# A change to a kernel

A Trainium2 kernel in Tile for eight cores. Each change is traced through the code before it is run; then its result is given, and at the end why.

## The inputs

From the reference program:

~~~python
D_MODEL = 2048
BATCH = 1
SEQ = 256
DEPTH = 1
HEAD_DIM = 128
MOBA_HEADS = D_MODEL // (2 * HEAD_DIM)
MOBA_BLOCK = 256
MOBA_TOPK = 3
MOBA_Q_CHUNK = 64
DIFF_HEADS = D_MODEL // (4 * HEAD_DIM)
DIFF_V_DIM = 2 * HEAD_DIM
DIFF_Q_BLOCK = 128
ROT_DIM = HEAD_DIM // 4
ROPE_THETA = 500000.0
D_FF = 4 * D_MODEL
PLE_DIM = 256
NORM_EPS = 1e-6
MOBA_WIDTH = MOBA_HEADS * HEAD_DIM
DIFF_QK_WIDTH = DIFF_HEADS * 2 * HEAD_DIM
DIFF_V_WIDTH = DIFF_HEADS * DIFF_V_DIM
IN_WIDTH = 3 * MOBA_WIDTH + 2 * DIFF_QK_WIDTH + DIFF_V_WIDTH + 2 * D_MODEL
kernel_name = "hybrid_moba_diffattn_gated_block"
F32 = jnp.float32
_drawn_inputs = setup_float32
def setup_float32(seed: int = 0) -> dict:
    key = jax.random.key(0)
    ks = jax.random.split(key, 24)
    n = lambda k_, shape, s: jax.random.normal(k_, shape, F32) * s
    gain = lambda k_, dim: 1.0 + 0.02 * jax.random.normal(k_, (DEPTH, dim), F32)
    return {
        "x": n(ks[0], (BATCH, SEQ, D_MODEL), 1.0),
        "p": n(ks[1], (DEPTH, BATCH, SEQ, PLE_DIM), 1.0),
        "w_in": n(ks[2], (DEPTH, D_MODEL, IN_WIDTH), D_MODEL ** -0.5),
        "w_br_moba": n(ks[3], (DEPTH, MOBA_WIDTH, D_MODEL), MOBA_WIDTH ** -0.5),
        "w_br_diff": n(ks[4], (DEPTH, DIFF_V_WIDTH, D_MODEL), DIFF_V_WIDTH ** -0.5),
        "w_out": n(ks[5], (DEPTH, D_MODEL, D_MODEL), D_MODEL ** -0.5),
        "lambda_q1": n(ks[6], (DEPTH, HEAD_DIM), 0.1),
        "lambda_k1": n(ks[7], (DEPTH, HEAD_DIM), 0.1),
        "lambda_q2": n(ks[8], (DEPTH, HEAD_DIM), 0.1),
        "lambda_k2": n(ks[9], (DEPTH, HEAD_DIM), 0.1),
        "diff_subln_g": gain(ks[10], DIFF_V_DIM),
        "g_mix_pre": gain(ks[11], D_MODEL),
        "g_mix_post": gain(ks[12], D_MODEL),
        "w_up": n(ks[13], (DEPTH, D_MODEL, D_FF), D_MODEL ** -0.5),
        "w_down": n(ks[14], (DEPTH, D_FF, D_MODEL), D_FF ** -0.5),
        "g_mlp_pre": gain(ks[15], D_MODEL),
        "g_mlp_post": gain(ks[16], D_MODEL),
        "w_ple_proj": n(ks[17], (DEPTH, PLE_DIM, D_MODEL), PLE_DIM ** -0.5),
        "w_ple_gate": n(ks[18], (DEPTH, D_MODEL, D_MODEL), D_MODEL ** -0.5),
        "g_ple_pre": gain(ks[19], D_MODEL),
        "g_ple_post": gain(ks[20], D_MODEL),
    }
def setup_float32(seed=0):
    import zlib
    import numpy as np
    out = dict(_drawn_inputs(seed))
    spreads = {}
    factors = {'diff_subln_g': 4.232,
     'g_mix_post': 4.345,
     'g_mlp_pre': 13.602,
     'g_mlp_post': 19.779,
     'g_ple_pre': 34.001,
     'g_ple_post': 26.587}
    for name, (base, spread) in spreads.items():
        noise = np.random.default_rng([zlib.crc32(name.encode()), seed]).standard_normal(out[name].shape)
        drawn = base * np.exp(spread * noise) if base else spread * noise
        out[name] = __import__('jax').numpy.asarray(drawn.astype(out[name].dtype))
    for name, factor in factors.items():
        out[name] = (out[name] * factor).astype(out[name].dtype)
    return out
def setup_inputs():
    return {k: jnp.asarray(v).astype(jnp.bfloat16) for k, v in setup_float32(0).items()}
~~~

## The kernel

This version passes the check below.

~~~python
import numpy as np
import ml_dtypes
import concourse.bass as bass
from concourse import mybir
F32 = mybir.dt.float32
BF = mybir.dt.bfloat16
ALU = mybir.AluOpType
ACTF = mybir.ActivationFunctionType
AX = mybir.AxisListType
D = 2048
NF = (64, 32)
NQ = (1, 2)
NS = (1, 2)
EPS = 1e-6
LAMBDA_INIT = 0.8 - 0.6
SCALE = 128 ** -0.5
CORES = ("core_a", "core_b", "hbm")
def input_shard_spec():
    return {
        "w_br_moba": (None, None, CORES),
        "w_br_diff": (None, None, CORES),
        "w_out": (None, None, CORES),
        "w_up": (None, None, CORES),
        "w_down": (None, CORES, None),
        "w_ple_proj": (None, None, CORES),
        "w_ple_gate": (None, None, CORES),
    }
def _consts():
    half = 16
    inv = 1.0 / (500000.0 ** (np.arange(half, dtype=np.float32) * 2.0 / 32))
    ang = np.arange(256, dtype=np.float32)[:, None] * inv[None, :]
    cs = np.stack([np.cos(ang), np.sin(ang)], axis=1).reshape(2, 128, 2, half)
    f = np.zeros((128, 64 + 128 + 16), np.float32)
    f[:, 0:64] = cs.transpose(1, 0, 2, 3).reshape(128, 64)
    p = np.arange(128)
    f[:, 64:192] = (p[:, None] % 16 == p[None, :] % 16).astype(np.float32) / D
    f[:, 192:208] = (p[:, None] % 16 == np.arange(16)[None, :]).astype(np.float32) / D
    b = np.zeros((128, 256), np.float32)
    b[:, 0:128] = np.eye(128)
    b[:, 128:256] = np.where(p[None, :] <= p[:, None], 0.0, -1e30)
    m = np.zeros((8, 128, 4), np.float32)
    for r in range(8):
        d = 1.0 if r >= 4 else 0.0
        m[r, :] = [d, 1 - d, d * EPS + (1 - d), d / 256.0]
    return f, b.astype(ml_dtypes.bfloat16), m
def kernel(tc, ins, outs):
    nc = tc.nc
    cf, cb, cm = _consts()
    cf_d = nc.inline_tensor(cf, name="cst_f")
    cb_d = nc.inline_tensor(cb, name="cst_b")
    cm_d = nc.inline_tensor(cm, name="cst_m")
    x, out = ins["x"][0], outs[0][0]
    groups = [list(range(8))]
    with (
        tc.sbuf_pool(name="w", bufs=1) as wp,
        tc.sbuf_pool(name="s", bufs=1) as sp,
        tc.psum_pool(name="ps", bufs=5) as pmm,
        tc.psum_pool(name="pt", bufs=3) as ptp,
    ):
        def mm_tile(shape, dt=F32):
            return pmm.tile(shape, dt, tag="mm", name="mm")
        def tp_tile(shape, dt=F32):
            return ptp.tile(shape, dt, tag="tp", name="tp")
        def st(name, shape, dt=F32):
            return sp.tile(shape, dt, name=name)
        recv, rffs, rfs = {}, [], []
        for h in range(2):
            recv["o", h] = st(f"ro{h}", [128, 8, 2, 128], BF)
            for j in range(2):
                recv["m", h, j] = st(f"rm{h}{j}", [128, 8, 128], BF)
            recv["mo", h] = st(f"rmo{h}", [128, 256], BF)
            recv["mss", h] = st(f"rms{h}", [128, 1])
            recv["u2", h] = st(f"ru2{h}", [128, 8, 2, 8, 16], BF)
            rffs.append(rff := st(f"rff{h}", [128, 8, 256], BF))
            if h == 0:
                recv["ff", h], recv["fg", h] = rff[0:96], rff[96:128]
            else:
                recv["ffa", h], recv["ffb", h] = rff[0:64], rff[64:96]
                for i in range(2):
                    recv["fg", h, i] = st(f"rfg{h}{i}", [128, 256], BF)
            for j in range(2):
                for q in range(NQ[h]):
                    recv["u3", h, j, q] = st(f"ru3{h}{j}{q}", [128, 8, 16, 8 // NQ[h]], BF)
            recv["r", h] = st(f"rr{h}", [1, 8, 16])
            recv["hc", h] = st(f"rhc{h}", [128, 256], BF)
            recv["ss", h] = st(f"rss{h}", [128, 8, NS[h]])
            rfs.append(rf := st(f"rf{h}", [128, 8, 256], BF))
            n = NF[h]
            for j in range(128 // n):
                recv["f", h, j] = rf[j * n:(j + 1) * n]
        keys = list(recv)
        flow = []
        ev = {}
        def after(i, other):
            tc.add_manual_dep(
                i.ins, other.ins.name,
                mybir.DependencyInfo(mybir.DependencyClass.Sync, mybir.DependencyReason.DATA),
                reason="keep the DMA queues short for the exchanges")
        def load(out, in_, depth=None, ev_=None):
            i = nc.sync.dma_start(out=out, in_=in_)
            if depth is not None and len(flow) >= depth:
                after(i, flow[-depth])
            if ev_ is not None:
                after(i, ev_)
            flow.append(i)
        def kview(name):
            return ins[name][0].rearrange("(k p) f -> p k f", p=128)
        cbt = st("cbt", [128, 256], BF)
        ident, maskb = cbt[:, 0:128], cbt[:, 128:256]
        gl = st("gl", [16, 128], BF)
        gl2 = st("gl2", [6, 128], BF)
        cft = st("cft", [128, 208])
        bones, bsel = cft[:, 64:192], cft[:, 192:208]
        xa = [wp.tile([128, D], BF, name=f"x{h}", tag=f"x{h}") for h in range(2)]
        for h in range(2):
            nc.scalar.dma_start(out=xa[h][:, 0:1024], in_=x[h * 128:(h + 1) * 128, 0:1024])
            if h == 0:
                nc.scalar.dma_start(out=cbt[:], in_=cb_d[:, :])
                nc.scalar.dma_start(out=gl[:], in_=ins["g_mix_pre"][0].rearrange("(k p) -> k p", p=128))
        pid = nc.sync.partition_id()
        base = nc.sync.snap(pid * 256 + (pid // 4) * 2048, min_val=0, max_val=3072 + 768)
        nc.gpsimd.dma_start(out=gl2[0:2, :], in_=ins["diff_subln_g"][0].rearrange("(k p) -> k p", p=128))
        for i, n in enumerate(["lambda_q1", "lambda_k1", "lambda_q2", "lambda_k2"]):
            nc.gpsimd.dma_start(out=gl2[2 + i:3 + i, :], in_=ins[n][0:1, :])
        win = kview("w_in")
        wqkv = wp.tile([128, 16, 768], BF, name="wqkv", tag="wqkv")
        for k0, k1 in ((0, 2), (2, 4), (4, 8), (8, 12), (12, 14), (14, 16)):
            for s in range(2):
                load(wqkv[:, k0:k1, s * 256:(s + 1) * 256], win[:, k0:k1, bass.ds(base + s * 1024, 256)])
            if k0 == 4:
                for h in range(2):
                    load(xa[h][:, 1024:2048], x[h * 128:(h + 1) * 128, 1024:2048])
            if k0 == 8:
                load(cft[:], cf_d[:, :])
        cmt = st("cmt", [128, 4])
        load(cmt[:], cm_d[bass.ds(pid, 1), :, :].rearrange("a p f -> (a p) f"))
        m_, m1_, mb_, ms_ = (cmt[:, i:i + 1] for i in range(4))
        for k0, k1 in ((0, 8), (8, 16)):
            load(wqkv[:, k0:k1, 512:768], win[:, k0:k1, bass.ds(base + 2048, 256)])
        wg = wp.tile([128, 16, 512], BF, name="wg", tag="wg")
        for kc in range(2):
            for s in range(2):
                load(wg[:, kc * 8:kc * 8 + 8, s * 256:(s + 1) * 256],
                     win[:, kc * 8:kc * 8 + 8, bass.ds(pid * 256 + (6144 + s * 2048), 256)])
        xs = [st(f"xs{h}", [128, 256], BF) for h in range(2)]
        gt = {n: st(n, [128, 256], BF) for n in ["g_mix_post", "g_mlp_pre", "g_mlp_post", "g_ple_pre", "g_ple_post"]}
        pt = st("pt", [128, 2, 256], BF)
        wpp = wp.tile([128, 2, 256], BF, name="wpp")
        def load_gain(n, ev_=None):
            load(gt[n][:], ins[n][0].rearrange("(c f) -> c f", c=8).unsqueeze(1).broadcast_to([8, 16, 256]), ev_=ev_)
        wbr = wp.tile([128, 2, 8, 256], BF, name="wbr", tag="wbr")
        for i, n in enumerate(["w_br_moba", "w_br_diff"]):
            load(wbr[:, i], kview(n))
        for h in range(2):
            load(xs[h][:], x[bass.ds(pid * 16 + h * 128, 16), :].rearrange("t (c f) -> c t f", c=8))
        for n in ["g_mix_post", "g_mlp_pre"]:
            load_gain(n)
        ET = mybir.EngineType
        with (
            tc.collective(replica_groups=groups, shared_outs=[recv[k][:] for k in keys], sems=len(keys)) as cc,
            tc.manual_schedule(engines={ET.PE, ET.Activation, ET.DVE, ET.Pool, ET.SP}),
        ):
            sem = dict(zip(keys, cc.sems))
            def send(key, src, **pattern):
                inc = cc.remote_dma_broadcast_einops(recv[key][:], src, remote_sem=sem[key], **pattern)
                cc.wait_inc(sem[key], inc, acquire=[recv[key][:]])
            nc.scalar.preload_act_table_set("natural_log_exp_and_others")
            warm = sp.tile([128, 512], BF, name="warm", tag="gT0")
            nc.vector.memset(warm[:], 1.0)
            wps = mm_tile([128, 512])
            for i in range(5):
                nc.tensor.matmul(wps[:], warm[:, 0:128], warm[:], start=True, stop=True)
            ones = st("ones", [128, 128])
            nc.vector.memset(ones[:], 1.0)
            eps_t = st("eps_t", [128, 1])
            nc.vector.memset(eps_t[:], EPS)
            mh = st("mh", [128, 16])
            nc.vector.memset(mh[:], -0.5)
            coef = st("coef", [128, 2, 2])
            nc.vector.memset(coef[:, 0, 0:1], 1.0)
            glT = st("glT", [128, 16])
            def gain_T():
                glp = tp_tile([128, 16], BF)
                nc.tensor.transpose(glp[:], gl[:], ident[0:16, 0:16])
                nc.vector.tensor_copy(out=glT[:], in_=glp[:])
            def rsqrt(dst, src, bias, scale, power=-0.5):
                nc.scalar.activation(dst, src, ACTF.Ln, bias=bias, scale=scale)
                return nc.scalar.activation(dst, dst, ACTF.Exp, scale=power)
            xT = [wp.tile([128, 16, 128], BF, name=f"xT{h}") for h in range(2)]
            ss0 = st("ss0", [128, 2, 2])
            r0 = st("r0", [128, 3, 2])
            rstd0, rq, rh = ([r0[:, i, h:h + 1] for h in range(2)] for i in range(3))
            def rpow(dst, src):
                nc.vector.tensor_scalar(dst, src, EPS, None, ALU.add)
                nc.gpsimd.tensor_tensor(out=dst, in0=dst, in1=mh[0:dst.shape[0], 0:dst.shape[1]], op=ALU.pow)
            def x_T(h, b):
                ta = tp_tile([128, 5, 128], BF)
                tb = mm_tile([128, 3, 128], BF)
                for k in range(8):
                    kk = b * 8 + k
                    nc.tensor.transpose(ta[:, k] if k < 5 else tb[:, k - 5], xa[h][:, kk * 128:(kk + 1) * 128], ident)
                nc.vector.tensor_tensor(
                    out=xT[h][:, b * 8:b * 8 + 5], in0=ta[:],
                    in1=glT[:, b * 8:b * 8 + 5].unsqueeze(2).broadcast_to([128, 5, 128]), op=ALU.mult)
                for k in range(3):
                    kk = b * 8 + 5 + k
                    nc.scalar.activation(xT[h][:, kk], tb[:, k], ACTF.Copy, scale=glT[:, kk:kk + 1])
            def x_sq(h, b):
                if h * b:
                    xb = xa[h][:, 1024:2048]
                    sq = wp.tile([128, 1024], BF, name="sqy", tag="wup1")
                    nc.vector.scalar_tensor_tensor(sq[:], xb, 1.0, xb, ALU.mult, ALU.mult, accum_out=ss0[:, b, h:h + 1])
                    return
                sq = wp.tile([128, D], BF, name="sqx", tag="wo")
                nc.scalar.activation(sq[:, 0:1024], xa[h][:, b * 1024:(b + 1) * 1024], ACTF.Square, accum_out=ss0[:, b, h:h + 1])
            def x_rstd():
                r = r0[:, 0]
                nc.vector.tensor_tensor(out=r, in0=ss0[:, 0], in1=ss0[:, 1], op=ALU.add)
                rsqrt(r, r, eps_t[:], 1.0 / D)
                nc.vector.tensor_scalar(r0[:, 1], r, SCALE, None, ALU.mult)
                nc.vector.tensor_scalar(r0[:, 2], r, 0.5, None, ALU.mult)
            tab = []
            def rope_table(h, eng):
                cs = cft[:, h * 32:h * 32 + 32].rearrange("p (s f) -> p s f", s=2)
                t = st(f"tab{h}", [128, 2, 4, 16])
                for s in range(2):
                    eng.tensor_scalar(t[:, s, 0:2], cs[:, s:s + 1].broadcast_to([128, 2, 16]), rq[h], None, ALU.mult)
                    eng.tensor_scalar(t[:, s, 2:4], cs[:, s:s + 1].broadcast_to([128, 2, 16]), rstd0[h], None, ALU.mult)
                tab.append(t)
            glT2 = st("glT2", [128, 6])
            pr = st("pr", [128, 2])
            def lambdas():
                glp2 = tp_tile([128, 6], BF)
                nc.tensor.transpose(glp2[:], gl2[:], ident[0:6, 0:6])
                nc.vector.tensor_copy(out=glT2[:], in_=glp2[:])
                nc.vector.tensor_tensor(out=pr[:], in0=glT2[:, 2:6:2], in1=glT2[:, 3:6:2], op=ALU.mult)
            def branch_coefficients():
                lp = tp_tile([128, 2])
                nc.tensor.matmul(lp[:], ones[:], pr[:], start=True, stop=True)
                le = st("le", [128, 2])
                nc.scalar.activation(le[:], lp[:], ACTF.Exp)
                lam = st("lam", [128, 1])
                nc.gpsimd.tensor_tensor(out=lam[:], in0=le[:, 0:1], in1=le[:, 1:2], op=ALU.subtract)
                nc.gpsimd.tensor_scalar(lam[:], lam[:], LAMBDA_INIT, None, ALU.add)
                mlam = st("mlam", [128, 1])
                nc.gpsimd.tensor_tensor(out=mlam[:], in0=lam[:], in1=m_, op=ALU.mult)
                nc.gpsimd.tensor_copy(out=coef[:, 0, 1:2], in_=m_)
                nc.gpsimd.tensor_scalar(coef[:, 1, 0:1], mlam[:], -1.0, None, ALU.mult)
                nc.gpsimd.tensor_tensor(out=coef[:, 1, 1:2], in0=m1_, in1=mlam[:], op=ALU.subtract)
                geff = st("geff", [128, 2])
                nc.gpsimd.tensor_scalar(geff[:], glT2[:, 0:2], 1.0 - LAMBDA_INIT, -1.0, ALU.mult, ALU.add)
                nc.gpsimd.tensor_scalar(geff[:], geff[:], m_, 1.0, ALU.mult, ALU.add)
                onesm = st("onesm", [128, 128], BF)
                nc.gpsimd.tensor_scalar(onesm[:], ones[:], ms_, None, ALU.mult)
                return geff, onesm
            gain_T()
            x_T(0, 0)
            x_T(1, 0)
            pq = [mm_tile([128, 512]) for h in range(2)]
            def qk_proj(h, k):
                nc.tensor.matmul(pq[h][:], xT[h][:, k], wqkv[:, k, 0:512], start=k == 0, stop=k == 15)
            for h in range(2):
                x_sq(h, 0)
            for h in range(2):
                for k in range(4):
                    qk_proj(h, k)
            for k in range(4, 8):
                for h in range(2):
                    qk_proj(h, k)
                if k == 4:
                    lambdas()
                if k in (5, 6):
                    x_T(k - 5, 1)
            for k in range(8, 16):
                for h in range(2):
                    qk_proj(h, k)
                if k == 8:
                    for h in range(2):
                        x_sq(h, 1)
                    x_rstd()
                    rope_table(0, nc.vector)
                    rope_table(1, nc.gpsimd)
                if k == 12:
                    geff, onesm = branch_coefficients()
            qks, qkT = [], []
            def rope(h):
                qk = sp.tile([128, 4, 128], BF, name="qk", tag="qk", bufs=2)
                x12 = pq[h][:].rearrange("p (j d) -> p j d", j=4)[:, :, 0:32].rearrange("p j (a f) -> p j a f", a=2)
                tc_ = st(f"tc{h}", [128, 4, 2, 16])
                ts_ = st(f"ts{h}", [128, 4, 2, 16])
                nc.vector.tensor_tensor(out=tc_[:], in0=x12, in1=tab[h][:, 0].unsqueeze(2).broadcast_to([128, 4, 2, 16]), op=ALU.mult)
                nc.vector.tensor_tensor(out=ts_[:], in0=x12, in1=tab[h][:, 1].unsqueeze(2).broadcast_to([128, 4, 2, 16]), op=ALU.mult)
                pqv = pq[h][:].rearrange("p (j d) -> p j d", j=4)[:, :, 32:128]
                nc.scalar.activation(qk[:, 0:2, 32:128], pqv[:, 0:2], ACTF.Copy, scale=rq[h])
                nc.scalar.activation(qk[:, 2:4, 32:128], pqv[:, 2:4], ACTF.Copy, scale=rstd0[h])
                nc.vector.tensor_tensor(out=qk[:, :, 0:16], in0=tc_[:, :, 0], in1=ts_[:, :, 1], op=ALU.subtract)
                nc.vector.tensor_tensor(out=qk[:, :, 16:32], in0=tc_[:, :, 1], in1=ts_[:, :, 0], op=ALU.add)
                qks.append(qk)
            qtp = {}
            def qk_T_pe(h):
                tp = qtp[h] = tp_tile([128, 4, 128], BF)
                for j in range(4):
                    nc.tensor.transpose(tp[:, j], qks[h][:, j], ident)
            def qk_T(h):
                qk_T_pe(h)
                qk_T_evac(h)
            def qk_T_evac(h):
                tp = qtp[h]
                qT = st(f"qkT{h}", [128, 4, 128], BF)
                nc.vector.tensor_copy(out=qT[:], in_=tp[:])
                qkT.append(qT)
            pr_, l, at, v = [], [], [], [None, None]
            def scores(h):
                sc = tp_tile([128, 2, 256])
                for j in range(2):
                    for kt in range(h + 1):
                        last = kt == h
                        nc.tensor.matmul(sc[:, j, kt * 128:(kt + 1) * 128], qkT[h][:, j], qkT[kt][:, 2 + j], start=True, stop=not last)
                        if last:
                            nc.tensor.matmul(sc[:, j, kt * 128:(kt + 1) * 128], ident, maskb, start=False, stop=True)
                return sc
            def row_max(h, sc):
                nm = st(f"nm{h}", [128, 2])
                nc.vector.tensor_reduce(nm[:], sc[:, :, 0:(h + 1) * 128], AX.X, ALU.max, negate=True)
                pr_.append(st(f"pr{h}", [128, 2, 256], BF))
                l.append(st(f"l{h}", [128, 2]))
                return nm
            def exp_scores(h, sc, nm, j):
                nk = (h + 1) * 128
                nc.scalar.activation(pr_[h][:, j, 0:nk], sc[:, j, 0:nk], ACTF.Exp, bias=nm[:, j:j + 1], accum_out=l[h][:, j:j + 1])
            def softmax(h, sc):
                nm = row_max(h, sc)
                for j in range(2):
                    exp_scores(h, sc, nm, j)
            def diag(h):
                rl = st(f"rl{h}", [128, 2])
                nc.vector.reciprocal(rl[:], l[h][:])
                wc = st(f"wc{h}", [128, 2, 2])
                nc.vector.tensor_tensor(out=wc[:], in0=coef[:], in1=rl[:].unsqueeze(2).broadcast_to([128, 2, 2]), op=ALU.mult)
                dg = sp.tile([128, 2, 2, 128], BF, name="dg", tag="dg")
                for i in range(2):
                    nc.vector.tensor_scalar(dg[:, i, 0], ident, wc[:, i, 0:1], None, ALU.mult)
                    nc.scalar.activation(dg[:, i, 1], ident, ACTF.Copy, scale=wc[:, i, 1:2])
                return dg
            def weights_T(h, dg):
                a = st(f"at{h}", [128, 2, 2, 128], BF)
                for kt in range(h + 1):
                    ap_ = tp_tile([128, 2, 128])
                    for i in range(2):
                        nc.tensor.matmul(ap_[:].rearrange("p a b -> p (a b)"), pr_[h][:, i, kt * 128:(kt + 1) * 128], dg[:, i].rearrange("p a b -> p (a b)"), start=i == 0, stop=i == 1)
                    if kt == 0:
                        nc.vector.tensor_copy(out=a[:, kt], in_=ap_[:])
                    else:
                        nc.scalar.copy(a[:, kt], ap_[:])
                at.append(a)
            pv = [mm_tile([128, 256]) for h in range(2)]
            def v_proj(h, k0, k1):
                for k in range(k0, k1):
                    nc.tensor.matmul(pv[h][:], xT[h][:, k], wqkv[:, k, 512:768], start=k == 0, stop=k == 15)
            def v_evac(h):
                v[h] = st(f"v{h}", [128, 256], BF)
                nc.scalar.activation(v[h][:], pv[h][:], ACTF.Copy, scale=rstd0[h])
            def head_out(h):
                po = tp_tile([128, 2, 128])
                for j in range(2):
                    for kt in range(h + 1):
                        nc.tensor.matmul(po[:, j], v[kt][:, j * 128:(j + 1) * 128], at[h][:, kt, j], start=kt == 0, stop=kt == h)
                so = st(f"so{h}", [128, 2, 128], BF)
                nc.scalar.activation(so[:], po[:], ACTF.Square)
                return po, so
            pss = {}
            def head_ss(h, so):
                pss[h] = tp_tile([128, 128])
                for j in range(2):
                    nc.tensor.matmul(pss[h][:], onesm[:], so[:, j], start=j == 0, stop=j == 1)
            def head_rstd(h):
                rb = sp.tile([128, 128], F32, name=f"rb{h}", tag=f"tc{h}")
                rsqrt(rb[:], pss[h][:], mb_, 1.0)
                return rb
            def head_norm(h, po, rb):
                ot = st(f"ot{h}", [128, 2, 128], BF)
                for j in range(2):
                    ev["o", h] = nc.vector.scalar_tensor_tensor(ot[:, j], po[:, j], geff[:, j:j + 1], rb[:], ALU.mult, ALU.mult)
                send(("o", h), ot[:], repeat="R p j t -> S p R j t")
            pgs = [mm_tile([128, 512]) for h in range(2)]
            def gate_proj(h, k0, k1):
                for k in range(k0, k1):
                    nc.tensor.matmul(pgs[h][:], xT[h][:, k], wg[:, k], start=k == 0, stop=k == 15)
            gT = []
            ths = {}
            def gate_sig(h):
                ths[h] = sp.tile([128, 4, 128], BF, name="th", tag="th", bufs=2)
                nc.scalar.activation(ths[h][:].rearrange("p a b -> p (a b)"), pgs[h][:], ACTF.Tanh, scale=rh[h])
            def gate_T(h):
                tp = tp_tile([128, 4, 128], BF)
                for j in range(4):
                    nc.tensor.transpose(tp[:, j], ths[h][:, j], ident)
                g_ = st(f"gT{h}", [128, 4, 128], BF)
                nc.vector.tensor_scalar(g_[:], tp[:], 0.5, 0.5, ALU.mult, ALU.add)
                gT.append(g_)
            pys, tas = {}, {}
            def branches(h, j):
                py = pys[h, j] = mm_tile([128, 2, 128])
                o = recv["o", h]
                for i in range(2):
                    for k in range(8):
                        nc.tensor.matmul(py[:, i], wbr[:, i, k, j * 128:(j + 1) * 128], o[:, i * 4 + k // 2, k % 2], start=k == 0, stop=k == 7)
            def mix(h, j):
                if j == 0:
                    tas[h] = (st(f"mx{h}", [128, 2, 128], BF), wp.tile([128, 2, 2, 128], F32, name="ta", tag="x0"))
                mx, ta = tas[h]
                g = gT[h][:].rearrange("p (i j) t -> p j i t", i=2)
                nc.vector.tensor_tensor(out=ta[:, j], in0=pys[h, j][:], in1=g[:, j], op=ALU.mult)
                ev["m", h] = nc.vector.tensor_tensor(out=mx[:, j], in0=ta[:, j, 0], in1=ta[:, j, 1], op=ALU.add)
                send(("m", h, j), mx[:, j], repeat="R p t -> S p R t")
            wo = wp.tile([128, 16, 256], BF, name="wo", tag="wo")
            wup = [wp.tile([128, 16, 256], BF, name=f"wup{q}", tag=f"wup{q}") for q in range(4)]
            def load_up(q, kcs, key):
                for kc in kcs:
                    load(wup[q][:, kc * 4:kc * 4 + 4], kview("w_up")[:, kc * 4:kc * 4 + 4, q * 256:(q + 1) * 256], None, ev[key])
            rope(0)
            rope(1)
            v_proj(0, 0, 8)
            qk_T(0)
            v_proj(1, 0, 3)
            sc0 = scores(0)
            qk_T_pe(1)
            softmax(0, sc0)
            qk_T_evac(1)
            v_proj(1, 3, 8)
            sc1 = scores(1)
            v_proj(0, 8, 16)
            v_proj(1, 8, 12)
            dg = diag(0)
            v_evac(0)
            weights_T(0, dg)
            nm1 = row_max(1, sc1)
            v_proj(1, 12, 16)
            po0, so0 = head_out(0)
            for j in range(2):
                exp_scores(1, sc1, nm1, j)
            v_evac(1)
            gate_proj(0, 0, 2)
            head_ss(0, so0)
            rb0 = head_rstd(0)
            dg = diag(1)
            nc.scalar.preload_act_table_set("exp_and_others")
            head_norm(0, po0, rb0)
            gate_proj(0, 2, 9)
            weights_T(1, dg)
            gate_proj(0, 9, 12)
            for kc in range(2):
                load(wo[:, kc * 8:kc * 8 + 8], kview("w_out")[:, kc * 8:kc * 8 + 8], ev_=ev["o", 0])
            load_gain("g_ple_pre", ev["o", 0])
            load(pt[:], ins["p"][0, 0].rearrange("(h t) f -> t h f", h=2), ev_=ev["o", 0])
            load(wpp[:], kview("w_ple_proj"), ev_=ev["o", 0])
            po1, so1 = head_out(1)
            gate_proj(0, 12, 14)
            head_ss(1, so1)
            gate_proj(0, 14, 16)
            gate_sig(0)
            branches(0, 0)
            gate_proj(1, 0, 1)
            gate_T(0)
            branches(0, 1)
            gate_proj(1, 1, 2)
            nc.scalar.preload_act_table_set("natural_log_exp_and_others")
            rb1 = head_rstd(1)
            nc.scalar.preload_act_table_set("exp_and_others")
            mix(0, 0)
            mix(0, 1)
            head_norm(1, po1, rb1)
            load_up(0, range(3), ("m", 0))
            gate_proj(1, 2, 10)
            ph = []
            pTs = {}
            def ple_T(h):
                tp = tp_tile([128, 2, 128], BF)
                for k in range(2):
                    nc.tensor.transpose(tp[:, k], pt[:, h, k * 128:(k + 1) * 128], ident)
                pT = st(f"pT{h}", [128, 2, 128], BF)
                nc.vector.tensor_copy(out=pT[:], in_=tp[:])
                pTs[h] = pT
            def ple_proj(h):
                pT = pTs[h]
                pp = tp_tile([128, 256])
                for k in range(2):
                    nc.tensor.matmul(pp[:], pT[:, k], wpp[:, k], start=k == 0, stop=k == 1)
                t = st(f"ph{h}", [128, 256])
                nc.scalar.activation(t[:], pp[:], ACTF.Copy, scale=0.5)
                ph.append(t)
            xg2 = []
            for h in range(2):
                t = sp.tile([128, 2, 2, 128], BF, name=f"xg{h}", tag=f"at{h}")[:, 0]
                nc.gpsimd.tensor_tensor(out=t.rearrange("p a b -> p (a b)"), in0=xs[h][:], in1=gt["g_mlp_pre"][:], op=ALU.mult)
                xg2.append(t)
            def sumsq(name, src, scale=1.0):
                sq = sp.tile([128, 256], BF, name="sqj", tag="sqj", bufs=2)
                ss = st(name, [128, 1])
                nc.scalar.activation(sq[:], src, ACTF.Square, scale=scale, accum_out=ss[:])
                return ss
            def rnorm(name, ss, power=-0.5, pool=False):
                pb = tp_tile([128, 1])
                nc.tensor.matmul(pb[:], bones, ss, start=True, stop=True)
                r = st(name, [128, 1])
                if pool:
                    rpow(r[:], pb[:])
                else:
                    rsqrt(r[:], pb[:], eps_t[:], 1.0, power)
                return r
            def send_u2(h):
                a, b = nab[h]
                mix_norm_d(h)
                dr = drs[h]
                tp = tp_tile([128, 2, 128])
                for j in range(2):
                    nc.tensor.matmul(tp[:, j], xg2[h][:, j], ident, start=True, stop=False)
                    nc.tensor.matmul(tp[:, j], b[:, j], dr, start=False, stop=True)
                uT = sp.tile([128, 2, 128], BF, name=f"u2T{h}", tag=f"ot{h}")[:].rearrange("p j (c t) -> p j c t", c=8)
                ev["u2", h] = nc.vector.tensor_copy(out=uT, in_=tp[:].rearrange("p j (c t) -> p j c t", c=8))
                send(("u2", h), uT, repeat="R p j c t -> S p R j c t")
            h1, hg4, r2sq, h2, s2 = [], [], [], {}, []
            pos = {}
            def out_proj(h):
                po = pos[h] = mm_tile([128, 256])
                for j in range(2):
                    for r in range(8):
                        nc.tensor.matmul(po[:], recv["m", h, j][:, r], wo[:, 2 * r + j], start=j + r == 0, stop=j + r == 8)
            def out_send(h):
                po = pos[h]
                mo = st(f"mo{h}", [128, 256], BF)
                sq = sp.tile([128, 256], BF, name="sqj", tag="sqj", bufs=2)
                ss = st(f"ss1{h}", [128, 1])
                ev["mo", h] = nc.scalar.activation(sq[:], po[:], ACTF.Square, accum_out=ss[:])
                nc.vector.tensor_copy(out=mo[:], in_=po[:])
                send(("mss", h), ss[:], rearrange="R (S t) f -> S (R t) f")
                send(("mo", h), mo[:], rearrange="R (S t) f -> S (R t) f")
            nab, us, r1s = {}, {}, {}
            drs = {}
            def mix_norm_d(h):
                dr = drs[h] = sp.tile([128, 2, 2, 128], BF, name="dg", tag="dg")[:, 0, 0]
                nc.vector.tensor_scalar(dr, ident, r1s[h][:], None, ALU.mult)
            def mix_norm_ab(h):
                mo = recv["mo", h]
                a = sp.tile([128, 256], F32, name=f"na{h}", tag="na", bufs=2)
                b = sp.tile([128, 2, 128], BF, name="nu", tag="nu", bufs=2)
                nc.vector.tensor_tensor(out=a[:], in0=mo[:], in1=gt["g_mix_post"][:], op=ALU.mult)
                nc.vector.tensor_tensor(out=b[:].rearrange("p a b -> p (a b)"), in0=a[:], in1=gt["g_mlp_pre"][:], op=ALU.mult)
                nab[h] = (a, b)
            def mix_norm_a(h):
                r1s[h] = rnorm(f"r1{h}", recv["mss", h][:], pool=h == 0)
            def mix_norm_c(h):
                send_u2(h)
            def mix_norm_h(h):
                a, b = nab[h]
                r1 = r1s[h]
                hh = sp.tile([128, 256], F32, name=f"h1{h}", tag=f"gT{h}")
                nc.vector.scalar_tensor_tensor(hh[:], a[:], r1[:], xs[h][:], ALU.mult, ALU.add)
                h1.append(hh)
                s2.append(sumsq(f"s2{h}", hh[:]))
            def mix_norm_rest(h):
                r2sq.append(rnorm(f"r2{h}", s2[h][:], -1.0))
                t = sp.tile([128, 2, 256], BF, name=f"hg{h}", tag=f"pr{h}")[:, 0]
                nc.vector.tensor_tensor(out=t, in0=h1[h][:], in1=gt["g_ple_pre"][:], op=ALU.mult)
                hg4.append(t)
            out_proj(0)
            out_send(0)
            load_up(0, range(3, 4), ("mo", 0))
            load_up(1, range(0, 2), ("mo", 0))
            gate_proj(1, 10, 16)
            gate_sig(1)
            nc.scalar.preload_act_table_set("natural_log_exp_and_others")
            mix_norm_a(0)
            mix_norm_ab(0)
            branches(1, 0)
            mix_norm_c(0)
            load_up(1, range(2, 3), ("u2", 0))
            gate_T(1)
            for h in range(2):
                ple_T(h)
            branches(1, 1)
            mix(1, 0)
            mix(1, 1)
            load_up(1, range(3, 4), ("m", 1))
            load_up(2, range(4), ("m", 1))
            mix_norm_h(0)
            for h in range(2):
                ple_proj(h)
            wdnA = wp.tile([128, 6, D], BF, name="wdnA", tag="wqkv")
            wdnB = wp.tile([128, 2, D], BF, name="wdnB", tag="wbr")
            wdn = [wdnA[:, f] if f < 6 else wdnB[:, f - 6] for f in range(8)]
            wpg = wp.tile([128, 16, 256], BF, name="wpg", tag="wg")
            aT = [st(f"aT{h}", [128, 8, 128], BF) for h in range(2)]
            pzs = {}
            def up(h, b, f):
                if f == 0:
                    pzs[h, b] = mm_tile([128, 4, 128])
                ff = b * 4 + f
                for k in range(16):
                    nc.tensor.matmul(pzs[h, b][:, f].rearrange("p (r t) -> p r t", r=8), wup[ff // 2][:, k, (ff % 2) * 128:(ff % 2) * 128 + 128], recv["u2", h][:, :, k % 2, k // 2], start=k == 0, stop=k == 15)
            def relu2(h, b):
                pz = pzs[h, b]
                rz = sp.tile([128, 4, 128], BF, name="rz", tag="rz", bufs=2)
                nc.scalar.activation(rz[:], pz[:], ACTF.Relu)
                nc.vector.tensor_tensor(out=aT[h][:, b * 4:b * 4 + 4], in0=pz[:], in1=rz[:], op=ALU.mult)
            fo = [wp.tile([128, 4, 512], BF, name=f"fo{h}", tag=f"x{h}") for h in range(2)]
            pds = {}
            def down(h, n, f0=0, f1=8):
                if f0 == 0:
                    pds[h, n] = mm_tile([128, 512])
                for f in range(f0, f1):
                    nc.tensor.matmul(pds[h, n][:], aT[h][:, f], wdn[f][:, n * 512:(n + 1) * 512], start=f == 0, stop=f == 7)
            def down_last(h, between=None):
                for i in range(2):
                    if i and between:
                        between()
                    n = 1 + h * i
                    for q in range(n):
                        pd = mm_tile([128, 256 // n])
                        lo = 1536 + i * 256 + q * 128
                        for f in range(8):
                            nc.tensor.matmul(pd[:], aT[h][:, f], wdn[f][:, lo:lo + 256 // n], start=f == 0, stop=f == 7)
                        dst = fo[h][:, 3, lo - 1536:lo - 1536 + 256 // n]
                        if i + q == n:
                            nc.vector.tensor_copy(out=dst, in_=pd[:])
                        else:
                            nc.scalar.copy(dst, pd[:])
                    if h:
                        send(("fg", h, i), fo[h][:, 3, i * 256:i * 256 + 256], rearrange="R (S t) f -> S (R t) f")
                if h == 0:
                    send(("fg", h), fo[h][:, 3], rearrange="R (S t) (c f) -> S (c t) R f", sizes={"c": 2})
            def down_out(h, n):
                pd = pds[h, n]
                if n % 2:
                    nc.vector.tensor_copy(out=fo[h][:, n], in_=pd[:])
                else:
                    nc.scalar.copy(fo[h][:, n], pd[:])
                if h:
                    if n == 1:
                        send(("ffa", h), fo[h][:, 0:2].rearrange("p n f -> p (n f)"), rearrange="R (S t) (c f) -> S (c t) R f", sizes={"c": 4})
                    if n == 2:
                        send(("ffb", h), fo[h][:, 2], rearrange="R (S t) (c f) -> S (c t) R f", sizes={"c": 2})
                elif n == 2:
                    send(("ff", h), fo[h][:, 0:3].rearrange("p n f -> p (n f)"), rearrange="R (S t) (c f) -> S (c t) R f", sizes={"c": 6})
            mid, pfs = {}, {}
            def ff_sum_early(h):
                t = wp.tile([128, 7, 256], F32, name="fs", tag="wup0")
                r = rffs[h]
                nc.vector.tensor_tensor(out=t[:, 0:4], in0=r[:, 0:4], in1=r[:, 4:8], op=ALU.add)
                nc.vector.tensor_tensor(out=t[:, 4:6], in0=t[:, 0:2], in1=t[:, 2:4], op=ALU.add)
                nc.vector.tensor_tensor(out=t[:, 6], in0=t[:, 4], in1=t[:, 5], op=ALU.add)
                pfs[h] = t[:, 6]
            def ff_sum_rows(h):
                pfs[h] = mm_tile([128, 256])
                for r in range(8):
                    nc.tensor.matmul(pfs[h][:], ident[0:96, :], rffs[h][0:96, r], start=r == 0, stop=False)
            def ff_sum_last(h):
                for i in range(2):
                    nc.tensor.matmul(pfs[h][:], selg[:, i], recv["fg", h, i][:], start=False, stop=i == 1)
            def mlp_norm_a(h):
                pf = pfs[h]
                ss = sumsq(f"s3{h}", pf[:], r2sq[h][:])
                a = sp.tile([128, 256], F32, name=f"na{h}", tag="na", bufs=2)
                b = sp.tile([128, 2, 128], BF, name="nu", tag="nu", bufs=2)
                nc.vector.scalar_tensor_tensor(a[:], pf[:], r2sq[h][:], gt["g_mlp_post"][:], ALU.mult, ALU.mult)
                nc.vector.tensor_tensor(out=b[:].rearrange("p a b -> p (a b)"), in0=a[:], in1=gt["g_ple_pre"][:], op=ALU.mult)
                mid[h] = (ss, a, b)
            def mlp_norm_b(h):
                ss, a, b = mid[h]
                us[h] = rnorm(f"r3{h}", ss[:])
            def mlp_norm_c(h):
                ss, a, b = mid[h]
                r3 = us[h]
                dr = sp.tile([128, 2, 2, 128], BF, name="dg", tag="dg")[:, 0, 0]
                nc.vector.tensor_scalar(dr, ident, r3[:], None, ALU.mult)
                for j in range(2):
                    tp = tp_tile([128, 128])
                    nc.tensor.matmul(tp[:], hg4[h][:, j * 128:j * 128 + 128], ident, start=True, stop=False)
                    nc.tensor.matmul(tp[:], b[:, j], dr, start=False, stop=True)
                    n = NQ[h]
                    uT = st(f"u3T{h}{j}", [128, n, 16, 8 // n], BF)
                    for q in range(n):
                        cc_ = slice(q * 128 // n, (q + 1) * 128 // n)
                        nc.vector.tensor_copy(out=uT[:, q].rearrange("p t c -> p c t"), in_=tp[:, cc_].rearrange("p (c t) -> p c t", t=16))
                        send(("u3", h, j, q), uT[:, q], repeat="R p t c -> S p R t c")
            def mlp_norm_h(h):
                ss, a, b = mid[h]
                hh = h2[h] = sp.tile([128, 2, 256], BF, name=f"h2{h}", tag=f"qkT{h}")[:, 0]
                nc.vector.scalar_tensor_tensor(hh, a[:], us[h][:], h1[h][:], ALU.mult, ALU.add)
            def mlp_norm_s(h):
                mid[h] = sumsq(f"s4{h}", h2[h])
            def send_h2(h):
                send(("hc", h), h2[h], rearrange="R (S t) f -> S (R t) f")
            def mlp_norm_d(h):
                pb = tp_tile([1, 16])
                nc.tensor.matmul(pb[:], mid[h][:], bsel, start=True, stop=True)
                r = st(f"r4{h}", [1, 16])
                nc.vector.tensor_copy(out=r[:], in_=pb[:])
                send(("r", h), r[:], repeat="R p t -> S p R t")
            mones = st("mones", [1, 1])
            nc.vector.memset(mones[:], 4.0)
            epsn = [st(f"epsn{h}", [128, 8 * NS[h]]) for h in range(2)]
            for h in range(2):
                nc.vector.memset(epsn[h][:], EPS / (8 * NS[h]))
            eps4 = st("eps4", [128, 1])
            nc.vector.memset(eps4[:], 4 * EPS)
            pgg, exs = {}, {}
            def ple_gate(h, k0=0, k1=16):
                if k0 == 0:
                    pgg[h] = mm_tile([128, 256])
                for k in range(k0, k1):
                    j, c = k // 8, k % 8
                    nc.tensor.matmul(pgg[h][:], recv["u3", h, j, c * NQ[h] // 8][:, :, :, c % (8 // NQ[h])].rearrange("p r t -> p (r t)"), wpg[:, 2 * c + j], start=k == 0, stop=k == 15)
            def ple_scale(h, pool):
                pr4 = tp_tile([128, 1])
                nc.tensor.matmul(pr4[:], recv["r", h][:].rearrange("p r t -> p (r t)"), mones[:], start=True, stop=True)
                r4 = st(f"r4n{h}", [128, 1])
                if pool:
                    nc.vector.tensor_scalar(r4[:], pr4[:], 4 * EPS, None, ALU.add)
                    nc.gpsimd.tensor_tensor(out=r4[:], in0=r4[:], in1=mh[:, 0:1], op=ALU.pow)
                else:
                    rsqrt(r4[:], pr4[:], eps4[:], 1.0)
                return r4
            es, fins = {}, {}
            def ple_tanh(h, r4):
                ex = sp.tile([128, 256], F32, name="pth", tag="nt", bufs=2)
                for i in range(NS[h]):
                    ii = slice(i * 256 // NS[h], (i + 1) * 256 // NS[h])
                    nc.scalar.activation(ex[:, ii], pgg[h][:, ii], ACTF.Tanh, scale=r4[:])
                es[h] = ex
            def ple_e(h):
                e = sp.tile([128, 256], F32, name=f"e{h}", tag="ta", bufs=2)
                sq = sp.tile([128, 256], BF, name="sqj", tag="sqj", bufs=2)
                ss = st(f"s5{h}", [128, NS[h]])
                for i in range(NS[h]):
                    ii = slice(i * 256 // NS[h], (i + 1) * 256 // NS[h])
                    nc.vector.scalar_tensor_tensor(e[:, ii], es[h][:, ii], 1.0, ph[h][:, ii], ALU.add, ALU.mult)
                    nc.scalar.activation(sq[:, ii], e[:, ii], ACTF.Square, accum_out=ss[:, i:i + 1])
                es[h] = e, ss
            def ple_ss(h):
                e, ss = es[h]
                send(("ss", h), ss[:], repeat="R p f -> S p R f")
                t = sp.tile([128, 256], F32, name=f"t{h}", tag="nt", bufs=2)
                ev["e", h] = nc.vector.tensor_tensor(out=t[:], in0=e[:], in1=gt["g_ple_post"][:], op=ALU.mult)
                es[h] = t
            def final_a(h):
                r5 = st(f"r5{h}", [128, 1])
                n = 8 * NS[h]
                m5 = st(f"m5{h}", [128, n])
                nc.vector.scalar_tensor_tensor(m5[:], recv["ss", h][:].rearrange("p r f -> p (r f)"), 1.0 / D, epsn[h][:], ALU.mult, ALU.add, accum_out=r5[:])
                nc.gpsimd.tensor_tensor(out=r5[:], in0=r5[:], in1=mh[:, 0:1], op=ALU.pow)
                fins[h] = r5
            def final_b(h):
                fin = st(f"fin{h}", [128, 256], BF)
                ev["fin", h] = nc.vector.scalar_tensor_tensor(fin[:], es[h][:], fins[h][:], recv["hc", h][:], ALU.mult, ALU.add)
                fins[h] = fin
            def final_send(h, j):
                send(("f", h, j), fins[h][j * NF[h]:(j + 1) * NF[h]], repeat="R p f -> S p R f")
            up(0, 0, 0)
            up(0, 0, 1)
            out_proj(1)
            out_send(1)
            load_up(3, range(4), ("mo", 1))
            mix_norm_rest(0)
            selg = sp.tile([128, 2, 128], BF, name="selg", tag="so0")
            nc.gpsimd.memset(selg[:], 0.0)
            for i in range(2):
                nc.gpsimd.tensor_scalar(selg[:, i, 96 + 16 * i:112 + 16 * i], bsel, float(D), None, ALU.mult)
            def keep_warm(n):
                wps = mm_tile([128, 256])
                for i in range(n):
                    nc.tensor.matmul(wps[:], ident, wpg[:, i], start=True, stop=True)
            up(0, 0, 2)
            mix_norm_ab(1)
            up(0, 0, 3)
            mix_norm_a(1)
            up(0, 1, 0)
            mix_norm_c(1)
            up(0, 1, 1)
            relu2(0, 0)
            for kc in range(8):
                load(wdn[kc], kview("w_down")[:, kc], 3, ev["u2", 1])
            load_gain("g_mlp_post")
            load(gt["g_ple_post"][:], ins["g_ple_post"][0:1, bass.ds(pid * 256, 256)].broadcast_to([128, 256]))
            for kc in range(2):
                load(wpg[:, kc * 8:kc * 8 + 8], kview("w_ple_gate")[:, kc * 8:kc * 8 + 8], 3)
            mix_norm_h(1)
            up(0, 1, 2)
            up(0, 1, 3)
            relu2(0, 1)
            for b in range(2):
                for f in range(4):
                    up(1, b, f)
                    if b + f == 0:
                        mix_norm_rest(1)
                relu2(1, b)
            for n in range(3):
                down(0, n, 0, 6)
            for n in range(3):
                down(0, n, 6, 8)
                down_out(0, n)
            down_last(0)
            down(1, 0)
            down_out(1, 0)
            ff_sum_early(0)
            down(1, 1)
            mlp_norm_a(0)
            down_out(1, 1)
            down(1, 2, 0, 3)
            mlp_norm_b(0)
            down(1, 2, 3, 7)
            mlp_norm_c(0)
            down(1, 2, 7, 8)
            down_out(1, 2)
            mlp_norm_h(0)
            mlp_norm_s(0)
            send_h2(0)
            down_last(1, lambda: mlp_norm_d(0))
            ple_gate(0, 0, 2)
            ff_sum_rows(1)
            ff_sum_last(1)
            mlp_norm_a(1)
            r40 = ple_scale(0, False)
            ple_gate(0, 2, 6)
            mlp_norm_b(1)
            ple_gate(0, 6, 11)
            nc.scalar.preload_act_table_set("exp_and_others")
            mlp_norm_c(1)
            ple_gate(0, 11, 16)
            mlp_norm_h(1)
            mlp_norm_s(1)
            ple_tanh(0, r40)
            keep_warm(2)
            mlp_norm_d(1)
            send_h2(1)
            ple_e(0)
            ple_ss(0)
            ple_gate(1, 0, 11)
            r41 = ple_scale(1, True)
            ple_gate(1, 11, 16)
            final_a(0)
            ple_tanh(1, r41)
            final_b(0)
            ple_e(1)
            ple_ss(1)
            for j in range(2):
                final_send(0, j)
            final_a(1)
            final_b(1)
            for j in range(4):
                final_send(1, j)
            for h in range(2):
                n = NF[h]
                for j in range(128 // n):
                    nc.sync.dma_start(
                        out=out[h * 128 + j * n:h * 128 + j * n + n, :],
                        in_=recv["f", h, j].rearrange("p r f -> p (r f)"),
                    )
~~~

## The check

Each version is built for the chip and then run in the instruction-level simulator with its race detector on. The run must end, and the outputs must be finite and agree with the reference within bounds. A version can fail by a data race, a semaphore race, a deadlock, NaN or inf, wrong values, a read of memory that it has not written, or a refusal by the build. The simulator fills memory that was never written with NaN and refuses most reads of bytes that still belong to an earlier tile. Tile gives a tile its slot at its first write; tiles of one tag take their slots in the order in which the code first writes them, while other ready work may be reordered; a deadlock over slots is found when the kernel is built. The race detector takes semaphore waits and drains, with what follows from them, as order. Queue order serves between TensorE's matmuls and transposes, except in the row-tile case below; on another engine it does not order a compute instruction's write after an earlier compute instruction's read, whatever the distance. It also counts as data races, when nothing orders them, two engines on one PSUM bank and 32-partition quadrant, reads included; two matmuls from different row tiles of one tiling mode into one bank and quadrant; and two Pool instructions in which different Q7 cores both read or both write the same 16 partitions, the cores being counted from each operand's start partition. A wait on an engine's compute instruction covers its earlier compute instructions. Most reads of SBUF or PSUM bytes last written under another tensor's name are refused, padding included.

## Change 1, to the kernel above

~~~diff
--- before.py
+++ after.py
@@ -1,6 +1,8 @@
 import numpy as np
 import ml_dtypes
 import concourse.bass as bass
+from concourse.libnrt import PhysicalAddress, logical_to_physical_core_id
+from concourse.replica_groups import get_dma_mask_from_physical
 from concourse import mybir
 F32 = mybir.dt.float32
 BF = mybir.dt.bfloat16
@@ -8,7 +10,7 @@
 ACTF = mybir.ActivationFunctionType
 AX = mybir.AxisListType
 D = 2048
-NF = (64, 32)
+NF = (64, 64)
 NQ = (1, 2)
 NS = (1, 2)
 EPS = 1e-6
@@ -754,8 +756,22 @@
                 fin = st(f"fin{h}", [128, 256], BF)
                 ev["fin", h] = nc.vector.scalar_tensor_tensor(fin[:], es[h][:], fins[h][:], recv["hc", h][:], ALU.mult, ALU.add)
                 fins[h] = fin
-            def final_send(h, j):
-                send(("f", h, j), fins[h][j * NF[h]:(j + 1) * NF[h]], repeat="R p f -> S p R f")
+            def final_send(h):
+                for arm in tc.SwitchCoreId([ET.Pool]):
+                    me = arm.logical % 8
+                    chip = [logical_to_physical_core_id(arm.logical - me + r, arm.node_id_4) for r in range(8)]
+                    root = PhysicalAddress.from_phys(chip[0], node_id=arm.node_id_4)
+                    for j in range(128 // NF[h]):
+                        rows = slice(j * NF[h], (j + 1) * NF[h])
+                        cc.remote_dma(
+                            recv["f", h, j][:, me], fins[h][rows], remote_sem=sem["f", h, j],
+                            pid=root.pnc, routing_id=root.rid,
+                            dma_engine_mask=get_dma_mask_from_physical(arm.pa.phys, root.phys))
+                    if me == 0:
+                        for j in range(128 // NF[h]):
+                            cc.wait_inc(
+                                sem["f", h, j], sum(get_dma_mask_from_physical(p, root.phys).bit_count() for p in chip),
+                                acquire=[recv["f", h, j]])
             up(0, 0, 0)
             up(0, 0, 1)
             out_proj(1)
@@ -766,6 +782,8 @@
             nc.gpsimd.memset(selg[:], 0.0)
             for i in range(2):
                 nc.gpsimd.tensor_scalar(selg[:, i, 96 + 16 * i:112 + 16 * i], bsel, float(D), None, ALU.mult)
+            for rf in rfs:
+                nc.gpsimd.memset(rf[:], 0.0)
             def keep_warm(n):
                 wps = mm_tile([128, 256])
                 for i in range(n):
@@ -840,15 +858,13 @@
             ple_gate(1, 11, 16)
             final_a(0)
             ple_tanh(1, r41)
-            final_b(0)
             ple_e(1)
             ple_ss(1)
-            for j in range(2):
-                final_send(0, j)
+            final_b(0)
+            final_send(0)
             final_a(1)
             final_b(1)
-            for j in range(4):
-                final_send(1, j)
+            final_send(1)
             for h in range(2):
                 n = NF[h]
                 for j in range(128 // n):
~~~

### Trace

1. The diff, hunk by hunk.
 - Imports add `PhysicalAddress`, `logical_to_physical_core_id` and `get_dma_mask_from_physical`.
 - `NF` goes from `(64, 32)` to `(64, 64)`. The keys `("f", 1, j)` drop from four to two, the receive views become 64 partitions, and `sems=len(keys)` falls by two.
 - `final_send(h)` replaces the broadcast by `cc.remote_dma` to one root core, under `tc.SwitchCoreId([ET.Pool])`. Its `wait_inc` is inside `if me == 0`.
 - Two `nc.gpsimd.memset(rf[:], 0.0)` are added after the `selg` writes. Each `rf` is [128, 8, 256] bf16.
 - The tail is reordered: `final_b(0)` moves behind `ple_ss(1)`, followed by `final_send(0)`, `final_a(1)`, `final_b(1)` and `final_send(1)`.

2. Shapes with the new `NF`. For h=1, n=64 and `128 // n` is 2, so j=0 gives `rf[0:64]` and j=1 gives `rf[64:128]`. In `final_send`, `rows` is 0:64 and then 64:128. The source `fins[h][rows]` is [64, 256], and the destination `recv["f", h, j][:, me]` is [64, 256] at slot `me` of 8. The store loop also has j in 0..1 and writes `out[h*128 + j*64 : +64]` from [64, 2048]. At h=1, j=1 that is rows 192 to 255. All 256 rows are covered once, and no index leaves its tensor.

3. Does the reorder block on the slots of tag `nt`, which has two? The tiles in order of first write are `pth` of h=0, `t0`, `pth` of h=1 and `t1`. `t0` now lives until `final_b(0)`, which follows the write of `t1` on VectorE. `pth` of h=0 is last read in `ple_e(0)`, so its slot is free before `pth` of h=1 needs one. `pth` of h=1 is last read by `ple_e(1)`, which precedes `ple_ss(1)` in program order. `t1` can take that slot while `t0` holds the other. No more than two are alive at once, and slots come from a free pool, so no cycle is forced. Tag `ta` holds `e0` and `e1` in two slots and is untouched.

4. Can the Pool wait on core 0 stall the ring? On core 0, Pool reaches the `wait_inc` of `("f", 0, j)` after issuing its ss(1) send. The other cores need for their f(0) sends `recv["ss", 0]`, `recv["hc", 0]` and their own `ple_e(1)` chain, which uses `recv["r", 1]`. Core 0 sends all three of those earlier. The pow of `final_a(1)` on core 0 stands behind the wait, and nothing in another core's f(0) send reads its result. With `final_send(0)` before `ple_ss(1)`, an ss(1) send would sit behind this wait; the new order avoids that.

5. Counts. Each arm sends with mask `get_dma_mask_from_physical(arm.pa.phys, root.phys)`. The root waits for the sum of `bit_count()` of the same function over the eight entries of `chip`. With one increment per engine of the mask, the sum matches: each core r contributes its own term, core 0 included. How `remote_dma` counts is not printed. Each key has its own semaphore and receives one send per core, so different phases cannot meet one wait. On cores 1 to 7 these semaphores are neither incremented nor waited on.

6. Who writes the bytes that the last stores read? On core 0, slot r of each `rf` is written by core r, for eight slots, and the wait acquires `recv["f", h, j]` before the sync-queue store. On core 3, for example, every send goes to `root`, which is `chip[0]`. No core addresses core 3, so its `rf` keeps what the Pool memset put there: zeros. Memset on GpSimd into SBUF is legal, and it prevents a read of unwritten bytes on that core.

7. Is the memset on core 0 ordered before remote writes into the same bytes? The memset follows the `selg` writes, and the sends of u2(1), ff and the later ones are issued from Pool after it. Core r's `final_b(0)` needs `recv["ss", 0]`, which core 0 issued after the memset on the same queue. The Trainium skill warns that consecutive Pool instructions are no barrier between Q7 cores, and a DMA issue is no completion of an earlier memset. The next Pool compute after the memsets whose result another engine awaits is the pow in `ple_scale(1, True)`. Core r's f(0) send does not depend on core 0 passing that. The order therefore rests on the queue and on whatever `cc` adds to a send, which is not printed. This stays a possible race with a very long distance.

8. What do the stores put into `out`? The closing loop has no core condition: `nc.sync.dma_start(out=out[...], in_=recv["f", h, j]...)` runs on all eight cores. Before the change, `repeat="R p f -> S p R f"` gave each core all eight column blocks, so every core's `out` held the full 256 by 2048 result. Now core 0 holds it, and cores 1 to 7 store 256 rows of zeros.

9. Is that difference visible to a comparison? No line declares an output sharding; only `input_shard_spec` exists. `outs[0][0]` is one full-size tensor per core program. If the comparison covers each core's output, seven of eight are finite and wholly wrong. If it takes core 0 alone, or if the tensor is shared, the outcome differs: a shared tensor would also be written by several cores without order. The printed lines do not state which output is compared. The former broadcast to all cores is the arrangement known to agree.

10. Neighbours. `fins[h]` is not rewritten after its send, so the source is stable. `ev["fin", h]` has no reader. The memsets run between the `selg` scalars and later sends, and `selg` is still complete before `ff_sum_last`. The two `rf` tiles are written by each Q7 core on its own partitions only. `r41` still precedes `ple_tanh(1)`.

11. Weighing. Slots, shapes, counts and the Pool wait close. Two matters remain: the unproved order of memset against remote write on core 0, which is possible only, and the zeros stored by seven cores, which happen on every schedule. The latter produces finite wrong contents wherever a core other than 0 is compared. The forecast is wrong values, with substantial doubt because the compared output is not printed.

Verdict before the run: it gives wrong values (chance of passing: 42 in 100).

### Result

The version failed with a data race.

~~~text
concourse.bass_interp.WorkerRaceCondition: Worker process crashed during simulation: 1 (exit code 1)
Worker 1 raised bass_rust.RaceCondition: Multi-core race on rf0_118: prior op issued by core 0, current op issued by core 1 (detected on core 0)
WRITE(rf0_118) without proper synchronization with prior op WRITE(rf0_118) which is core 0 Pool instruction #30, but this WRITE is only synchronized with core 0 Pool instructions through #29.
Prior Instruction I-850 :  PL Memset out=[dt.bfloat16@rf0_118_set:[[2048, 128], [1, 2048]]] mode=Const constant=0  update:S[Pool_88]++1 layer=timed_kernel
Current Instruction I-1452 :  PL RemoteDMAHostgenTriggerAnt wait:S[monotonic_255]>=R[Pool_monotonic_255_cnt] out=[dt.bfloat16@rf0_118_set+256:[[2048, 64], [1, 256]]] in=[dt.bfloat16@fin0_1437_set:[[256, 64], [1, 256]]] local_sem_update=SyncUpdate(sync_type='semaphore', id=158, ant_name='DMAHOSTGEN3_88', update_mode='sem-add-imm', update_value=16, update_reg=None) dma_engine_masks=[65535] alu_ops=[0] n_srcs=[1] n_dsts=[1] dst_core_ids=[4] dst_routing_ids=[0] dst_write_sems=[114] dst_write_sem_names=['collective_13_88'] src_core_ids=[256] src_read_sems=[256] src_read_sem_names=['']  layer=timed_ [cut]
Prior Instruction Traceback:
File "kernel.py", line 786, in kernel
nc.gpsimd.memset(rf[:], 0.0)
Current Instruction Traceback:
File "kernel.py", line 864, in kernel
final_send(0)
File "kernel.py", line 766, in final_send
cc.remote_dma(
~~~

## Trying a fix

Step 7 found it: core 1's `final_send(0)` writes `rf0`, ordered only through core 0's Pool #29, while the memset is #30. #29 is likely the last `selg` write, awaited by `ff_sum_last(1)`. Both `rf` memsets, `rf1` too, must precede an awaited Pool instruction; moving them before `selg` does that.

~~~diff
--- before.py
+++ after.py
@@ -780,9 +780,9 @@
             mix_norm_rest(0)
             selg = sp.tile([128, 2, 128], BF, name="selg", tag="so0")
+            for rf in rfs:
+                nc.gpsimd.memset(rf[:], 0.0)
             nc.gpsimd.memset(selg[:], 0.0)
             for i in range(2):
                 nc.gpsimd.tensor_scalar(selg[:, i, 96 + 16 * i:112 + 16 * i], bsel, float(D), None, ALU.mult)
-            for rf in rfs:
-                nc.gpsimd.memset(rf[:], 0.0)
             def keep_warm(n):
                 wps = mm_tile([128, 256])
~~~

TensorE on core 0 waits for `selg` before the work that leads to its `u3` and `r` sends of h=1. Every core needs those for `ple_e(1)`, and its ss(1) send precedes `final_send(0)` on Pool. The wait now covers both memsets. No count or space changes. The remaining risk is the zeros stored by cores 1 to 7, if their outputs are compared, and the untested count of `remote_dma`. Chance of passing: 77 in 100.

The patched version passed the check.

The pass confirms that the wait on `selg` covers both memsets and reaches the peers' sends; the patched version was not run on a chip. It cures the fault and keeps the whole change, though the `selg` writes now stand behind the two memsets. Naming #29 was an inference, which the pass fits. "must precede an awaited Pool instruction" is too strong: a memset on another engine whose later results are awaited would serve too.

## Why change 1 failed

The check's rule decides: between these two writes only semaphore waits and drains, with what follows from them, are order, and a wait on an engine's compute instruction covers its earlier compute instructions. The kernel before the change had no memset of `rf`, so the peers' writes met no earlier write there.

On a chip only the checker objects: the memset precedes core 1's write by most of the kernel.

The trace in hindsight. Step 7 found the pair and the missing wait, even the pow that comes too late, but closed with "This stays a possible race with a very long distance". Distance does not count: the detector asks for a chain of waits, and step 7 had shown that the one candidate was not in core 1's path. Step 11 then put this below the zeros of step 8.

Steps 8 and 9 are right that cores 1 to 7 store zeros, but the patched version keeps those stores and passes, so they are not a fault under this check.

Step 4 is false in treating `wait_inc` as a Pool wait that blocks core 0. It only declares the count; core 0's later reads and writes of the acquired `recv` views wait. Neither the pow of `final_a(1)` nor a later ss(1) send would stand behind it. The last sentence of step 5 is false as well: the arms of cores 1 to 7 announce nothing, so the join pads their counts up to core 0's total, and the closing stores, which come after the join, wait for that total on those cores too.

To carry over. To carry over, when a new initialising write targets a buffer that peers write remotely, trace a chain of semaphore waits or drains to the peer's send, from that write or from a later compute instruction of its engine; under this check, distance and later issues on the same Pool queue that nothing awaits supply none.
